# Rework of the kernel's opening: first RMS norm, forget-gate chain, early weight and bias loads, and the engine schedules around them

A Trainium2 kernel in raw Bass, reviewed for correctness before it was run.

## The reference

~~~python
import math
import jax, jax.numpy as jnp
from jax import lax
import numpy as np
D_MODEL = 1024
BATCH = 1
SEQ = 512
DEPTH = 2
N_MIXERS = 2
N_HEADS = 16
HEAD_DIM = D_MODEL // N_HEADS
ATTN_WIDTH = N_HEADS * HEAD_DIM
Q_BLOCK = 128
CONV_WIDTH = D_MODEL
CONV_TAPS = 3
PLE_DIM = 256
N_ATTN_LAYERS = (DEPTH + 1) // 2
N_CONV_LAYERS = DEPTH // 2
ATTN_IN_COLS = 4 * ATTN_WIDTH + N_HEADS
CONV_IN_COLS = 4 * CONV_WIDTH
RMS_EPS = 1e-6
kernel_name = "fox_shortconv_interleaved_hybrid"
def rmsnorm(x, g):
    xf = x.astype(jnp.float32)
    y = xf * lax.rsqrt(jnp.mean(xf * xf, axis=-1, keepdims=True) + RMS_EPS)
    return (y * g.astype(jnp.float32)).astype(x.dtype)
def fox_attention(q, k, v, log_f):
    b, s, h, dh = q.shape
    nb = s // Q_BLOCK
    scale = 1.0 / math.sqrt(dh)
    c = jnp.cumsum(log_f, axis=1)
    c_keys = jnp.transpose(c, (0, 2, 1))
    q_blocks = jnp.transpose(q.reshape(b, nb, Q_BLOCK, h, dh), (1, 0, 2, 3, 4))
    c_blocks = jnp.transpose(c.reshape(b, nb, Q_BLOCK, h), (1, 0, 3, 2))
    starts = jnp.arange(nb, dtype=jnp.int32) * Q_BLOCK
    k_pos = jnp.arange(s, dtype=jnp.int32)
    def one_block(args):
        qi, ci, start = args
        logits = jnp.einsum('bqhd,bkhd->bhqk', qi, k).astype(jnp.float32) * scale
        logits = logits + ci[..., :, None] - c_keys[:, :, None, :]
        q_pos = start + jnp.arange(Q_BLOCK, dtype=jnp.int32)
        causal = k_pos[None, :] <= q_pos[:, None]
        logits = jnp.where(causal[None, None], logits, -jnp.inf)
        probs = jax.nn.softmax(logits, axis=-1)
        return jnp.einsum('bhqk,bkhd->bqhd', probs.astype(v.dtype), v)
    out = lax.map(one_block, (q_blocks, c_blocks, starts))
    return jnp.transpose(out, (1, 0, 2, 3, 4)).reshape(b, s, h, dh)
def fox_mixer(h, w_in, b_f, w_out):
    b, s, _ = h.shape
    proj = h @ w_in
    q = proj[..., 0 * ATTN_WIDTH:1 * ATTN_WIDTH].reshape(b, s, N_HEADS, HEAD_DIM)
    k = proj[..., 1 * ATTN_WIDTH:2 * ATTN_WIDTH].reshape(b, s, N_HEADS, HEAD_DIM)
    v = proj[..., 2 * ATTN_WIDTH:3 * ATTN_WIDTH].reshape(b, s, N_HEADS, HEAD_DIM)
    z = proj[..., 3 * ATTN_WIDTH:4 * ATTN_WIDTH]
    f_logit = proj[..., 4 * ATTN_WIDTH:].astype(jnp.float32) + b_f.astype(jnp.float32)
    log_f = jax.nn.log_sigmoid(f_logit)
    o = fox_attention(q, k, v, log_f).reshape(b, s, ATTN_WIDTH)
    return (o * jax.nn.silu(z)) @ w_out
def causal_depthwise_conv(u, w):
    s = u.shape[1]
    u_pad = jnp.pad(u, ((0, 0), (CONV_TAPS - 1, 0), (0, 0)))
    y = u_pad[:, 0:s] * w[0]
    for tap in range(1, CONV_TAPS):
        y = y + u_pad[:, tap:tap + s] * w[tap]
    return y
def conv_mixer(h, w_in, conv_w, w_out):
    proj = h @ w_in
    gate_b = proj[..., 0 * CONV_WIDTH:1 * CONV_WIDTH]
    gate_c = proj[..., 1 * CONV_WIDTH:2 * CONV_WIDTH]
    h_in = proj[..., 2 * CONV_WIDTH:3 * CONV_WIDTH]
    z = proj[..., 3 * CONV_WIDTH:4 * CONV_WIDTH]
    y = gate_b * causal_depthwise_conv(gate_c * h_in, conv_w)
    return (y * jax.nn.silu(z)) @ w_out
def setup_inputs(seed: int = 0) -> dict:
    key = jax.random.key(seed)
    ks = jax.random.split(key, 16)
    f32 = jnp.float32
    d = D_MODEL
    x = jax.random.normal(ks[0], (BATCH, SEQ, d), f32)
    p = jax.random.normal(ks[1], (DEPTH, BATCH, SEQ, PLE_DIM), f32)
    attn_w_in = jax.random.normal(ks[2], (N_ATTN_LAYERS, d, ATTN_IN_COLS), f32) * d ** -0.5
    attn_b_f = jax.random.uniform(ks[3], (N_ATTN_LAYERS, N_HEADS), f32, 1.0, 4.0)
    attn_w_out = jax.random.normal(ks[4], (N_ATTN_LAYERS, ATTN_WIDTH, d), f32) * ATTN_WIDTH ** -0.5
    conv_w_in = jax.random.normal(ks[5], (N_CONV_LAYERS, d, CONV_IN_COLS), f32) * d ** -0.5
    conv_kernel = jax.random.normal(ks[6], (N_CONV_LAYERS, CONV_TAPS, CONV_WIDTH), f32) * CONV_TAPS ** -0.5
    conv_w_out = jax.random.normal(ks[7], (N_CONV_LAYERS, CONV_WIDTH, d), f32) * CONV_WIDTH ** -0.5
    norm_pre = 1.0 + 0.05 * jax.random.normal(ks[8], (DEPTH, d), f32)
    norm_post = 1.0 + 0.05 * jax.random.normal(ks[9], (DEPTH, d), f32)
    pe_norm = 1.0 + 0.05 * jax.random.normal(ks[10], (DEPTH, d), f32)
    pe_w_gate = jax.random.normal(ks[11], (DEPTH, d, d), f32) * d ** -0.5
    pe_w_proj = jax.random.normal(ks[12], (DEPTH, PLE_DIM, d), f32) * PLE_DIM ** -0.5
    return {"x": x, "p": p,
            "attn_w_in": attn_w_in, "attn_b_f": attn_b_f, "attn_w_out": attn_w_out,
            "conv_w_in": conv_w_in, "conv_kernel": conv_kernel, "conv_w_out": conv_w_out,
            "norm_pre": norm_pre, "norm_post": norm_post,
            "pe_norm": pe_norm, "pe_w_gate": pe_w_gate, "pe_w_proj": pe_w_proj}
def reference(x, p, attn_w_in, attn_b_f, attn_w_out, conv_w_in, conv_kernel, conv_w_out,
              norm_pre, norm_post, pe_norm, pe_w_gate, pe_w_proj):
    for i in range(DEPTH):
        h = rmsnorm(x, norm_pre[i])
        j = i // N_MIXERS
        if i % N_MIXERS == 0:
            y = fox_mixer(h, attn_w_in[j], attn_b_f[j], attn_w_out[j])
        else:
            y = conv_mixer(h, conv_w_in[j], conv_kernel[j], conv_w_out[j])
        x = x + rmsnorm(y, norm_post[i])
        gate = jax.nn.sigmoid(rmsnorm(x, pe_norm[i]) @ pe_w_gate[i])
        x = x + gate * (p[i] @ pe_w_proj[i])
    return x
_drawn_inputs = setup_inputs
def setup_inputs(seed=0):
    import zlib
    import numpy as np
    out = dict(_drawn_inputs(seed))
    spreads = {}
    factors = {'pe_norm': 5.23}
    for name, (base, spread) in spreads.items():
        noise = np.random.default_rng([zlib.crc32(name.encode()), seed]).standard_normal(out[name].shape)
        drawn = base * np.exp(spread * noise) if base else spread * noise
        out[name] = __import__('jax').numpy.asarray(drawn.astype(out[name].dtype))
    for name, factor in factors.items():
        out[name] = (out[name] * factor).astype(out[name].dtype)
    return out
~~~

## The kernel before

This version passed the check below.

Parts that the change does not touch are left out, as marked.

~~~python
from contextlib import ExitStack
import numpy as np
import concourse.bass as bass
from concourse import mybir
F32 = mybir.dt.float32
F32R = mybir.dt.float32r
ALU = mybir.AluOpType
ACT = mybir.ActivationFunctionType
P = 128
SEQ = 512
D = 1024
KT = D // P
TT = SEQ // P
HEADS = 16
DH = D // HEADS
PAIRS = HEADS // 2
PLE = 256
PLE_KT = PLE // P
TAPS = 3
EPS = 1e-6
MASKED = -1e30
RING = 4
RAW = 2
LOGIT_BUFS = 4
PT_STEP = (TT - 1) * P
PLE_STEPS = KT // 2
WIDE = 2
STEP_QKVZ = 0
TAIL_STEPS = 2 * (KT - 1) + PLE_STEPS
STEP_OUT = [STEP_QKVZ + 4 * PAIRS, STEP_QKVZ + 4 * PAIRS + TAIL_STEPS + 4 * KT]
STEP_PLE = [s + KT - 1 for s in STEP_OUT]
STEP_GATE = [s + PLE_STEPS for s in STEP_PLE]
STEP_CONV = STEP_OUT[0] + TAIL_STEPS
SLOT_QKVZ = 0
SLOT_OUT = [SLOT_QKVZ + 4 * PAIRS, SLOT_QKVZ + 4 * PAIRS + 6 * KT]
SLOT_GATE = [s + KT for s in SLOT_OUT]
SLOT_CONV = SLOT_GATE[0] + KT
SLOTS = SLOT_GATE[1] + KT
PLE_AFTER = [6, 8]
F_PART = 32
TR_BANKS = 3
SUM_IN_PSUM = 3
USE_V = 0
USE_T = -8
ACT_H = [0, 3 * KT]
ACT_U = [KT, 4 * KT]
ACT_G = [2 * KT, 5 * KT]
SCORE_AT = {0: 0, 1: 1, 2: 2, 3: 3, 6: 4, 7: 5, 8: 6, 9: 7}
TRANSPOSE_AT = {3: 0, 4: 1, 5: 2, 6: 3, 9: 4, 10: 5, 11: 6, 12: 7}
PV_AT = {8: 0, 13: 1}
SUM_AT = {9: 0, 14: 1}
WEIGHTS_AT = 2
V_AT = 14
GROUPS = 16
PLE_COPY_AT = {0: [1], 1: [2, 3]}
P_AT = 4
NORM_AFTER = KT - 3
BEHIND = 3
LO_TILES = 2
def wait(eng, sem, count):
    if not isinstance(count, int) or count > 0:
        eng.wait_ge(sem, count)
def stream(slot):
    return slot + sum(slot > s + after for s in SLOT_OUT for after in PLE_AFTER)
# ... lines 65 to 68 left out
def trunk(nc, xT_in, pT_in, weights, f_in, b_f_in, pre_in, post_in, pe_in, taps_in, outT):
    negc_dram = nc.dram_tensor("negc_scratch", [HEADS, SEQ], F32).ap()
    ctx = ExitStack()
    with ctx:
        def sb(name, shape, dt=F32, at=ctx):
            return at.enter_context(nc.sbuf_tensor(name, shape, dt))
        def sem(name):
            return ctx.enter_context(nc.semaphore(name))
# ... lines 77 to 96 left out
        sq = [sb(f"sq{i}", [P, SEQ], at=norms) for i in range(2)]
        acc = sb("acc", [P, SEQ], at=norms)
        ln_ms = sb("ln_ms", [P, SEQ], at=norms)
        f_part = ExitStack()
        f_raw = sb("f_raw", [P, KT, F_PART], at=f_part)
        f_w = sb("f_w", [P, KT, 2 * F_PART], F32R, f_part)
        ones_f = sb("ones_f", [HEADS, SEQ], at=f_part)
        f_half = sb("f_half", [HEADS, SEQ], at=f_part)
        f_x = [sb(f"f_x{i}", [HEADS, SEQ], at=f_part) for i in range(2)]
        f_abs = sb("f_abs", [HEADS, SEQ], at=f_part)
        f_ln = sb("f_ln", [HEADS, SEQ], at=f_part)
        f_negc = f_abs
        f_part.close()
        late = ExitStack()
        conv = ExitStack()
        cv_c = sb("cv_c", [P, SEQ], at=conv)
        cv_w = sb("cv_w", [P, TAPS - 1 + SEQ], at=conv)
        cv_y = [sb(f"cv_y{i}", [P, SEQ], at=conv) for i in range(2)]
        cv_z = sb("cv_z", [P, SEQ], at=conv)
# ... lines 116 to 145 left out
        ps_pj = [ctx.enter_context(nc.psum_tensor(f"ps_pj{i}", [P, SEQ], F32)) for i in range(2)]
        ps_sc = [ctx.enter_context(nc.psum_tensor(f"ps_sc{i}", [P, SEQ], F32)) for i in range(2)]
        ps_tr = [ctx.enter_context(nc.psum_tensor(f"ps_tr{i}", [P, SEQ], F32)) for i in range(TR_BANKS)]
        ps_o = ctx.enter_context(nc.psum_tensor("ps_o", [P, SEQ], F32))
# ... lines 150 to 158 left out
        pj_done = sem("pj_done")
        pj_free = [sem(f"pj_free{i}") for i in range(2)]
        f_hi_done = sem("f_hi_done")
        f_ready = sem("f_ready")
        f_done = sem("f_done")
        f_half_done = sem("f_half_done")
        f_self = sem("f_self")
        tr_done = sem("tr_done")
        tr_free = [sem(f"tr_free{i}") for i in range(TR_BANKS)]
        consts = sem("consts")
        ones_ready = sem("ones_ready")
        x_sq = sem("x_sq")
        x_acc = sem("x_acc")
        act_hi_done = sem("act_hi_done")
        act_ready = sem("act_ready")
        f_chain = sem("f_chain")
        f_act = sem("f_act")
        negc_stored = sem("negc_stored")
        bias_loaded = [sem(f"bias_loaded{h}") for h in range(2)]
# ... lines 178 to 232 left out
        def _(sp):
            def load_slot(slot, place):
                wait(sp, w_ready, slot - RAW + 1)
                src = weights[bass.ds(slot, 1), :, :].rearrange("o p (k c) -> p (o k) c", c=P)
                sp.dma_start(w_raw[place % RAW][:], src).then_inc(w_loaded[place % RAW], 16)
            def load_bias(a, h):
                wait(sp, logit_ready, 8 * a - 8 + 4 * h + 4)
                for i in range(TT):
                    n = (i + 1) * P
                    row = negc_dram[bass.ds(2 * a + h, 1), 0:n]
                    sp.dma_start(bias[h][:, i, 0:n], row.to_broadcast([P, n])).then_inc(bias_loaded[h], 16)
            for k in range(KT):
                sp.dma_start(xT[:, k, :], xT_in[k]).then_inc(x_loaded[k], 16)
                if k == 0:
                    sp.dma_start(g_pre[:], pre_in).then_inc(g_loaded[0], 16)
                    sp.dma_start(f_raw[:], f_in).then_inc(f_loaded, 16)
                if k == 1 or k == 3:
                    load_slot(k // 2, k // 2)
            sp.dma_start(b_f[:], b_f_in).then_inc(g_loaded[1], 16)
            for slot in range(2, 6):
                load_slot(slot, slot)
            sp.dma_start(g_post[:], post_in).then_inc(g_loaded[2], 16)
            sp.dma_start(g_pe[:], pe_in).then_inc(g_loaded[3], 16)
            sp.dma_start(taps[:], taps_in).then_inc(g_loaded[4], 16)
            sp.wait_ge(f_chain, 3)
            sp.dma_start(negc_dram, f_negc[:]).then_inc(negc_stored, 16)
            sp.wait_ge(negc_stored, 16)
            def turn(m):
                load_bias(m, 0)
                load_slot(6 + 4 * m, 6)
                load_slot(7 + 4 * m, 7)
                load_bias(m, 1)
                load_slot(8 + 4 * m, 8)
                load_slot(9 + 4 * m, 9)
            turn(0)
            with sp.Fori(1, PAIRS) as m:
                turn(m)
            after = stream(SLOT_CONV) + RAW
            for slot in range(6 + 4 * PAIRS, after):
                load_slot(slot, slot)
                if slot == 7 + 4 * PAIRS:
                    sp.wait_ge(act_ready, ACT_U[0] + KT)
                    sp.dma_start(p_in[:], pT_in[0]).then_inc(p_loaded, 16)
            with sp.Fori(0, KT) as m:
                for j in range(4):
                    load_slot(4 * m + after + j, after + j)
            sp.wait_ge(p_ready, 1)
            sp.dma_start(p_in[:], pT_in[1]).then_inc(p_loaded, 16)
            for slot in range(after + 4 * KT, stream(SLOTS)):
                load_slot(slot, slot)
            for m in range(KT):
                for i, tokens in enumerate(parts(1, m)):
                    sp.wait_ge(x_new, 3 * KT + m + i + 1)
                    sp.dma_start(outT[m, :, tokens], xT[:, m, tokens]).then_inc(stored, 16)
            sp.wait_ge(stored, 16 * (KT + 1))
        @block.gpsimd
        def _(pool):
            nc.gpsimd.memset(ident[:], 0.0).then_inc(consts, 1)
            pool.wait_ge(consts, 1)
            nc.gpsimd.affine_select(out=ident[:], in_=ident[:], compare_op=ALU.not_equal, fill=1.0, base=0,
                                    pattern=[[-1, P]], channel_multiplier=1).then_inc(consts, 1)
            nc.gpsimd.memset(mean_f[:], 1.0 / D).then_inc(consts, 1)
            nc.gpsimd.memset(future[:], 0.0).then_inc(consts, 1)
            pool.wait_ge(consts, 4)
            nc.gpsimd.affine_select(out=future[:], in_=future[:], compare_op=ALU.is_ge, fill=MASKED, base=0,
                                    pattern=[[-1, P]], channel_multiplier=1).then_inc(consts, 1)
            pool.wait_ge(consts, 5)
            def weight_lo(slot, place):
                pool.wait_ge(w_hi_done, slot + stream(place) - place + 1)
                if place in [slot + 3 for slot in SLOT_GATE]:
                    pool.wait_ge(w_ready, stream(place))
                for k in range(0, KT, LO_TILES):
                    tiles = slice(k, k + LO_TILES)
                    last = nc.gpsimd.tensor_tensor(w_lo[place % RING][:, tiles], w_raw[stream(place) % RAW][:, tiles],
                                                   w_hi[place % RING][:, tiles], ALU.subtract)
                last.then_inc(w_ready, 1)
            def mask(a, h):
                pool.wait_ge(bias_loaded[h], 64 * a + 64)
                for i in range(TT):
                    diagonal = bias[h][:, i, i * P:(i + 1) * P]
                    nc.gpsimd.tensor_tensor(diagonal, diagonal, future[:], ALU.add).then_inc(bias_ready[h], 1)
            def turn(m):
                weight_lo(3 + 4 * m, 3)
                weight_lo(4 + 4 * m, 4)
                mask(m, 0)
                weight_lo(5 + 4 * m, 5)
                weight_lo(6 + 4 * m, 6)
                mask(m, 1)
            pool.wait_ge(f_hi_done, 1)
            nc.gpsimd.tensor_tensor(f_w[:, :, F_PART:2 * F_PART], f_raw[:], f_w[:, :, 0:F_PART], ALU.subtract
                                    ).then_inc(f_ready, 1)
            for slot in range(3):
                weight_lo(slot, slot)
            with pool.Fori(0, PAIRS) as m:
                turn(m)
            weight_lo(SLOT_OUT[0] + 3, SLOT_OUT[0] + 3)
            def add_square(n):
                if n % KT > 0:
                    pool.wait_ge(sq_ready, n - n // KT)
                    pool.wait_ge(acc_done, n)
                    nc.gpsimd.tensor_tensor(acc[:], acc[:], sq[n % 2][:], ALU.add).then_inc(acc_done, 1)
            for l in range(2):
                for m in range(KT):
# ... lines 336 to 347 left out
        def _(act):
            def weight_hi(slot, place):
                position = stream(place)
                act.wait_ge(w_loaded[position % RAW], 16 * (position // RAW + 1) + (16 // RAW) * (slot - place))
                if place >= RING:
                    act.wait_ge(pj_done, last_step(place - RING) + 1 + (slot - place))
                nc.scalar.copy(w_hi[place % RING][:], w_raw[position % RAW][:]).then_inc(w_hi_done, 1)
            def ple_weight_hi(l, k):
                position = ple_stream(l, k)
                act.wait_ge(w_loaded[position % RAW], 16 * (position // RAW + 1))
                nc.scalar.copy(w_ple_hi[:, k], w_raw[position % RAW][:].rearrange("p k c -> p (k c)")
                               ).then_inc(w_hi_done, 1)
            def log_exp_tables():
                nc.scalar.preload_act_table_set("natural_log_exp_and_others")
            log_exp_tables()
            act.wait_ge(f_loaded, 16)
            nc.scalar.copy(f_w[:, :, 0:F_PART], f_raw[:]).then_inc(f_hi_done, 1)
            act.wait_ge(g_loaded[0], 16)
            for k in range(KT):
                act.wait_ge(x_loaded[k], 16)
                nc.scalar.activation(act_hi[0][:, k, :], xT[:, k, :], ACT.Copy, scale=g_pre[:, 0, k:k + 1]
                                     ).then_inc(act_hi_done, 1)
                wait(act, x_acc, k - 1)
                nc.scalar.activation(sq[k % 2][:], xT[:, k, :], ACT.Square).then_inc(x_sq, 1)
                if k % 2 == 1 and k < 4:
                    weight_hi(k // 2, k // 2)
            def norm_scale(n, out, power=-0.5):
                act.wait_ge(ms_done, n + 1)
                nc.scalar.activation(ln_ms[:], ps_o[:], ACT.Ln, bias=EPS).then_inc(ln_done, 1)
                act.wait_ge(ln_done, n + 1)
                nc.scalar.activation(out, ln_ms[:], ACT.Exp, scale=power).then_inc(rs_ready, 1)
            def norm_keep():
                nc.scalar.activation(rs[:], ln_ms[:], ACT.Exp, scale=-0.5).then_inc(rs_kept, 1)
            act.wait_ge(f_done, 1)
            nc.scalar.copy(f_half[:], ps_sc[0][F_PART:F_PART + HEADS, :]).then_inc(f_half_done, 1)
            norm_scale(0, rs[:])
            weight_hi(2, 2)
            def score_exp(u, m0, jj):
                act.wait_ge(logit_ready, count(u + 1 - 8, 8, m0, jj))
                b, n = u % LOGIT_BUFS, (u % TT + 1) * P
                nc.scalar.activation(logit[b][:, 0:n], logit[b][:, 0:n], ACT.Exp, scale=-1.0, bias=nmax[:, b:b + 1],
                                     accum_out=rsum[:, b:b + 1]).then_inc(exp_done, 1)
            def pt_round(u, m0, jj):
                n = USE_T + 9 * m0 + u
                act.wait_ge(tr_done, count(USE_T + u + 1, 9, m0, jj))
                if u % TT == 0:
                    wait(act, pv_done, count(u // TT - 2, 2, m0, jj))
                i = u % TT
                nc.scalar.copy(causal(pt_hi, i), ps_tr[n % TR_BANKS][:, 0:(i + 1) * P].rearrange("p (k c) -> p k c", c=P)
                               ).then_inc(pt_hi_done, 1)
            def head_half(h, m0, jj):
                act.wait_ge(pv_done, count(h - 1, 2, m0, jj))
                wait(act, o_free, count(h + 1 - 4, 2, m0, jj))
                own, other = slice(h * DH, h * DH + DH), slice(DH - h * DH, 2 * DH - h * DH)
                nc.scalar.copy(o_half[own, :], ps_o[other, :]).then_inc(o_half_done, 1)
            def turn(m0, jj, project, attend):
                m = m0 + 2 * jj
                b = m0 % 2
                s = STEP_QKVZ + 4 * m0
                for g in range(GROUPS):
# ... lines 408 to 411 left out
                    if g == 1 and attend:
                        act.wait_ge(pj_free[(s - 1) % 2], halved(STEP_QKVZ - 1, 4, m0, jj) + 1)
                        nc.scalar.activation(z_tanh[:], scaled[1][:], ACT.Tanh, scale=0.5
                                             ).then_inc(z_tanh_done, 1)
                    if g in (4, 5) and project:
                        h = g - 4
                        act.wait_ge(pj_free[s % 2], halved(STEP_QKVZ, 4, m0, jj) + 1)
                        for r in range(2):
                            last = nc.scalar.copy(q_hi[b][h][r * DH:r * DH + DH, :], scaled[0][h * DH:h * DH + DH, :])
                        last.then_inc(q_hi_done, 1)
                    if g == 8 and project:
                        act.wait_ge(pj_free[(s + 1) % 2], halved(STEP_QKVZ + 1, 4, m0, jj) + 1)
                        for h in range(2):
                            own = slice(h * DH, h * DH + DH)
                            last = nc.scalar.copy(k_st[b][h][own, :], scaled[1][own, :])
                        last.then_inc(k_hi_done, 1)
                    if g == WEIGHTS_AT and not project:
                        weight_hi(SLOT_OUT[0] + 3, SLOT_OUT[0] + 3)
                    if g % 4 == WEIGHTS_AT and project:
                        weight_hi(count(3 + g // 4, 4, m0, jj), 3 + 4 * m0 + g // 4)
                    if not attend and g == 3:
                        act.wait_ge(f_chain, 1)
                        nc.scalar.activation(f_ln[:], f_abs[:], ACT.Exp, scale=-1.0).then_inc(f_act, 1)
                        act.wait_ge(f_act, 1)
                        nc.scalar.activation(f_ln[:], f_ln[:], ACT.Ln, bias=1.0).then_inc(f_act, 1)
                        nc.scalar.preload_act_table(ACT.Tanh)
                    if attend and g in SUM_AT:
                        head_half(SUM_AT[g], m0, jj)
                    if g == V_AT and project:
                        n = USE_V
                        act.wait_ge(tr_done, count(USE_V + 1, 9, m0, jj))
                        wait(act, pv_done, count(0, 2, m0, jj))
                        dst = v_st[:].rearrange("p t (a b c) -> p t a b c", a=2, c=DH)
                        src = ps_tr[n % TR_BANKS][:].rearrange("p (t h c) -> p t h c", h=2, c=DH)
                        for h in range(2):
                            last = nc.scalar.copy(dst[:, :, h, h, :], src[:, :, h, :])
                        last.then_inc(v_hi_done, 1)
                    if attend and g == GROUPS - 1:
                        act.wait_ge(u_ready, m)
                        nc.scalar.copy(act_hi[1][:, bass.ds(m - 1, 1), :], o_u[:].rearrange("p (o c) -> p o c", o=1)
                                       ).then_inc(act_hi_done, 1)
            turn(0, 0, True, False)
            turn(1, 0, True, True)
            with act.Fori(0, (PAIRS - 2) // 2) as jj:
# ... lines 456 to 458 left out
            def square(n, src):
                if n == 2 * KT:
                    act.wait_ge(g_scaled, WIDE + 1)
                    nc.scalar.activation(ps_wide[:], src, ACT.Square).then_inc(acc_done, 1)
                elif n % KT == 0:
                    act.wait_ge(ms_done, n // KT + 1)
                    nc.scalar.activation(acc[:], src, ACT.Square).then_inc(acc_done, 1)
                else:
                    wait(act, acc_done, n - 1)
                    nc.scalar.activation(sq[n % 2][:], src, ACT.Square).then_inc(sq_ready, 1)
            for l in range(2):
                a_g, a_h = act_hi[l], act_hi[1 - l]
# ... lines 471 to 473 left out
                for m in range(KT):
# ... lines 475 to 482 left out
                    if m == 0:
                        act.wait_ge(g_loaded[2], 16)
                    last = nc.scalar.activation(yT[:, m, :], bank[:], ACT.Copy, scale=g_post[:, l, m:m + 1])
                    if m != WIDE:
# ... lines 487 to 494 left out
                norm_scale(3 * l + 1, ps_o[:])
                act.wait_ge(g_loaded[3], 16)
                def ple_copy(m):
                    s = STEP_PLE[l] + m
                    act.wait_ge(pj_done, s + 1)
                    nc.scalar.copy(pleT[:, m, :], ps_pj[s % 2][:]).then_inc(pj_free[s % 2], 1)
                ple_copy(0)
                for m in range(KT):
# ... lines 503 to 510 left out
                def gate_copy(m):
                    wait(act, g_scaled, (WIDE + 1) * l)
                    s = STEP_GATE[l] + m
                    act.wait_ge(pj_done, s + 1)
                    nc.scalar.copy(g_raw[m][:], ps_pj[s % 2][:]).then_inc(pj_free[s % 2], 1)
                def gate_weight(m):
                    if m < KT + 3 * (l == 0):
                        weight_hi(SLOT_GATE[l] + m, SLOT_GATE[l] + m)
                gate_copy(0)
                gate_copy(1)
                norm_scale(3 * l + 2, ps_o[:])
                nc.scalar.preload_act_table(ACT.Tanh)
                gate_weight(4)
                def gate_next(m):
                    if l == 0 and m >= 0:
                        act.wait_ge(x_new, KT + m + 1)
                        nc.scalar.activation(a_h[:, m, :], xT[:, m, :], ACT.Copy, scale=g_pre[:, 1, m:m + 1]
                                             ).then_inc(act_hi_done, 1)
                        square(2 * KT + m, xT[:, m, :])
# ... lines 530 to 547 left out
                if l == 0:
# ... lines 549 to 551 left out
                    with act.Fori(0, KT) as m:
# ... lines 553 to 556 left out
                        act.wait_ge(pj_free[sz % 2], sz // 2 + 1 + 2 * m)
                        nc.scalar.activation(cv_t[:], cv_z[:], ACT.Tanh, scale=0.5).then_inc(cz_tanh, 1)
                        act.wait_ge(cv_self, 6 * m + 6)
                        nc.scalar.copy(act_hi[0][:, bass.ds(m, 1), :], cv_z[:].rearrange("p (o c) -> p o c", o=1)
                                       ).then_inc(act_hi_done, 1)
        @block.vector
        def _(dve):
            nc.vector.memset(ones_f[:], 1.0).then_inc(ones_ready, 1)
            for k in range(KT):
                dve.wait_ge(act_hi_done, k + 1)
                nc.vector.scalar_tensor_tensor(act_lo[0][:, k, :], xT[:, k, :], g_pre[:, 0, k:k + 1],
                                               act_hi[0][:, k, :], ALU.mult, ALU.subtract
                                               ).then_inc(act_ready, 1)
                dve.wait_ge(x_sq, k + 1)
                if k == 0:
                    nc.vector.tensor_copy(acc[:], sq[0][:]).then_inc(x_acc, 1)
                else:
                    dve.wait_ge(x_acc, k)
                    nc.vector.tensor_tensor(acc[:], acc[:], sq[k % 2][:], ALU.add).then_inc(x_acc, 1)
            dve.wait_ge(f_half_done, 1)
            nc.vector.tensor_tensor(f_x[0][:], ps_sc[0][0:HEADS, :], f_half[:], ALU.add).then_inc(f_self, 1)
            dve.wait_ge(rs_ready, 1)
            def f_logits():
                dve.wait_ge(f_self, 1)
                nc.vector.tensor_tensor(f_x[1][:], f_x[0][:], rs[0:HEADS, :], ALU.mult).then_inc(f_self, 1)
                dve.wait_ge(g_loaded[1], 16)
                dve.wait_ge(f_self, 2)
                nc.vector.tensor_scalar(f_x[0][:], f_x[1][:], b_f[:], None, ALU.add).then_inc(f_self, 1)
                dve.wait_ge(f_self, 3)
                nc.vector.scalar_tensor_tensor(f_abs[:], f_x[0][:], -1.0, f_x[0][:], ALU.mult, ALU.max
                                               ).then_inc(f_chain, 1)
            def f_sums():
                dve.wait_ge(f_act, 2)
                nc.vector.scalar_tensor_tensor(f_x[1][:], f_x[0][:], 0.0, f_ln[:], ALU.min, ALU.subtract
                                               ).then_inc(f_chain, 1)
                dve.wait_ge(ones_ready, 1)
                dve.wait_ge(f_chain, 2)
                nc.vector.tensor_tensor_scan(f_negc[:], ones_f[:], f_x[1][:], 0.0, ALU.mult, ALU.subtract
                                             ).then_inc(f_chain, 1)
            def score_logits(u, m0, jj):
                h, i, b, n = u // TT, u % TT, u % LOGIT_BUFS, (u % TT + 1) * P
                dve.wait_ge(sc_done, count(u + 1 - 8, 8, m0, jj))
                if i == 0:
                    dve.wait_ge(bias_ready[h], count(0, 4, m0, jj))
                if u >= LOGIT_BUFS:
                    dve.wait_ge(tr_done, count(USE_T + u - 4 + 1, 9, m0, jj))
                else:
                    wait(dve, tr_done, count(USE_T - 9 + u + 4 + 1, 9, m0, jj))
                nc.vector.memset(gap[:, b:b + 1], 0.0)
                nc.vector.tensor_tensor_reduce(out=logit[b][:, 0:n], in0=ps_sc[u % 2][:, 0:n], in1=bias[h][:, i, 0:n],
# ... lines 607 to 615 left out
            def pt_rest(u, m0, jj):
                n, i = USE_T + 9 * m0 + u, u % TT
                dve.wait_ge(pt_hi_done, count(u + 1 - 8, 8, m0, jj))
                nc.vector.tensor_tensor(causal(pt_lo, i), ps_tr[n % TR_BANKS][:, 0:(i + 1) * P].rearrange("p (k c) -> p k c", c=P),
                                        causal(pt_hi, i), ALU.subtract).then_inc(tr_free[n % TR_BANKS], 1)
            def head_sum(h, m0, jj):
                dve.wait_ge(o_half_done, count(h - 1, 2, m0, jj))
                own = slice(h * DH, h * DH + DH)
                nc.vector.tensor_tensor(o_u[own, :], ps_o[own, :], o_half[own, :], ALU.add).then_inc(o_free, 1)
            def turn(m0, jj, project, attend):
                m = m0 + 2 * jj
                b = m0 % 2
                s = STEP_QKVZ + 4 * m0
                def scale(j):
                    bank = (s + j) % 2
                    dve.wait_ge(pj_done, count(STEP_QKVZ + j + 1, 4, m0, jj))
                    nc.vector.scalar_tensor_tensor(scaled[j % 2][:], ps_pj[bank][:], DH ** -0.5 if j == 0 else 1.0,
                                                   rs[:], ALU.mult, ALU.mult).then_inc(pj_free[bank], 1)
                for g in range(GROUPS):
                    if g == 0 and attend:
                        scale(-1)
                    if g == 4 and project:
                        scale(0)
                    if g == 4 and not attend:
                        f_logits()
                        scale(1)
                        f_sums()
                    if g == 8 and project and attend:
                        scale(1)
                    if g == 12 and project:
                        dve.wait_ge(q_lo_done, m + 1)
                        scale(2)
                    if attend and g - 1 in SCORE_AT:
                        normalise(SCORE_AT[g - 1], m0, jj)
# ... lines 650 to 711 left out
            for l in range(2):
# ... lines 713 to 794 left out
                with dve.Fori(0, KT) as m:
# ... lines 796 to 807 left out
                    nc.vector.scalar_tensor_tensor(cv_y[1][:], cv_w[:, 1:1 + SEQ], taps[:, 1, bass.ds(m, 1)],
                                                   cv_y[0][:], ALU.mult, ALU.add).then_inc(cv_self, 1)
                    dve.wait_ge(cv_self, 6 * m + 2)
                    nc.vector.scalar_tensor_tensor(cv_y[0][:], cv_w[:, 0:SEQ], taps[:, 0, bass.ds(m, 1)],
                                                   cv_y[1][:], ALU.mult, ALU.add).then_inc(cv_self, 1)
                    dve.wait_ge(cv_self, 6 * m + 3)
                    dve.wait_ge(pj_done, 4 * m + s[2] + 1)
# ... lines 815 to 817 left out
                    dve.wait_ge(rs_kept, 2)
                    nc.vector.tensor_tensor(cv_z[:], bank[3][:], rs[:], ALU.mult).then_inc(pj_free[s[3] % 2], 1)
                    dve.wait_ge(cz_tanh, m + 1)
                    nc.vector.scalar_tensor_tensor(cv_t[:], cv_t[:], 1.0, cv_z[:], ALU.add, ALU.mult
# ... lines 822 to 825 left out
                    dve.wait_ge(cv_self, 6 * m + 5)
                    nc.vector.tensor_tensor(cv_z[:], cv_y[1][:], cv_t[:], ALU.mult).then_inc(cv_self, 1)
                    dve.wait_ge(act_hi_done, m + ACT_U[1] + 1)
                    tile = bass.ds(m, 1)
                    nc.vector.tensor_tensor(act_lo[0][:, tile, :], cv_z[:].rearrange("p (o c) -> p o c", o=1),
                                            act_hi[0][:, tile, :], ALU.subtract).then_inc(act_ready, 1)
        @block.tensor
        def _(pe):
            def products(bank, place, a, ks, first, last, w=None, tokens=slice(0, SEQ)):
                for k in ks:
                    w_h = w_hi[place % RING][:, k, :] if w is None else w[k][0]
# ... lines 837 to 842 left out
            act0, act1 = (act_hi[0], act_lo[0]), (act_hi[1], act_lo[1])
            def transposes(n, tiles):
                for t, tile in enumerate(tiles):
                    last = nc.tensor.transpose(ps_tr[n % TR_BANKS][:, t * P:(t + 1) * P], tile, ident[:])
                last.then_inc(tr_done, 1)
            def norm_mean(n):
                if n == 0:
                    pe.wait_ge(consts, 3)
                    pe.wait_ge(x_acc, KT)
                else:
                    pe.wait_ge(acc_done, KT * n)
                nc.tensor.matmul(ps_o[:], mean_f[:], acc[:], start=True, stop=True).then_inc(ms_done, 1)
            pe.wait_ge(f_ready, 1)
            for k in range(KT + BEHIND):
                if k < KT:
                    pe.wait_ge(act_ready, k + 1)
                    nc.tensor.matmul(ps_sc[0][0:2 * F_PART, :], f_w[:, k, :], act_hi[0][:, k, :], start=k == 0,
                                     stop=False)
                    end = nc.tensor.matmul(ps_sc[0][0:2 * F_PART, :], f_w[:, k, :], act_lo[0][:, k, :], start=False,
                                           stop=k == KT - 1)
                    if k == KT - 1:
                        end.then_inc(f_done, 1)
                if k == KT + BEHIND - 1:
                    norm_mean(0)
                if k >= BEHIND:
                    if k == BEHIND:
                        pe.wait_ge(w_ready, SLOT_QKVZ + 1)
                    end = products(ps_pj[STEP_QKVZ % 2], SLOT_QKVZ, act0, [k - BEHIND], 0, KT - 1)
            end.then_inc(pj_done, 1)
            pe.wait_ge(w_ready, SLOT_QKVZ + 2)
            for k in range(KT):
                end = products(ps_pj[(STEP_QKVZ + 1) % 2], SLOT_QKVZ + 1, act0, [k], 0, KT - 1)
            end.then_inc(pj_done, 1)
            def turn(m0, jj, project, attend):
                b = m0 % 2
                for g in range(GROUPS):
                    j = g // 4
                    s = STEP_QKVZ + 4 * m0 + j
                    if attend and g in TRANSPOSE_AT:
                        u = TRANSPOSE_AT[g]
                        pe.wait_ge(prob_ready, count(u + 1 - 8, 8, m0, jj))
                        wait(pe, tr_free[(USE_T + u) % TR_BANKS], tr_uses(USE_T + u, m0, jj))
                        transposes(USE_T + u, [logit[u % LOGIT_BUFS][:, k * P:(k + 1) * P] for k in range(u % TT + 1)])
                    if g == V_AT and project:
                        sv = STEP_QKVZ + 4 * m0 + 2
                        pe.wait_ge(pj_free[sv % 2], halved(STEP_QKVZ + 2, 4, m0, jj) + 1)
                        wait(pe, tr_free[USE_V % TR_BANKS], tr_uses(USE_V, m0, jj))
                        transposes(USE_V, [scaled[0][:, t * P:(t + 1) * P] for t in range(TT)])
                    if attend and g in SCORE_AT:
                        u = SCORE_AT[g]
                        h, i = u // TT, u % TT
                        if g == 0:
                            pe.wait_ge(qk_ready, count(0, 1, m0, jj))
                        if m0 == 1 and g == 0:
                            pe.wait_ge(f_chain, 1)
                        wait(pe, logit_ready, count(u - 8 - 1, 8, m0, jj))
                        queries, keys = slice(i * P, (i + 1) * P), slice(0, (i + 1) * P)
                        nc.tensor.matmul(ps_sc[u % 2][:, keys], q_hi[1 - b][h][:, queries], k_st[1 - b][h][:, keys],
                                         start=True, stop=False)
                        nc.tensor.matmul(ps_sc[u % 2][:, keys], q_lo[1 - b][h][:, queries], k_st[1 - b][h][:, keys],
                                         start=False, stop=True).then_inc(sc_done, 1)
                    if project and (m0 > 0 or j >= 2):
                        if g % 4 == 0:
                            pe.wait_ge(w_ready, count(SLOT_QKVZ + j + 1, 4, m0, jj))
                            wait(pe, pj_free[s % 2], halved(STEP_QKVZ + j, 4, m0, jj))
                        k = 2 * (g % 4)
                        end = products(ps_pj[s % 2], s, act0, [k, k + 1], 0, KT - 1)
                        if g % 4 == 3:
                            end.then_inc(pj_done, 1)
                    elif not project and g < 2 * (KT - 1):
                        j, k = g // (KT - 1), g % (KT - 1)
                        s = STEP_OUT[0] + j
                        if k == 0:
                            pe.wait_ge(w_ready, SLOT_OUT[0] + j + 1)
                            pe.wait_ge(pj_free[s % 2], s // 2)
                        if j == 0:
                            pe.wait_ge(act_ready, ACT_U[0] + k + 1)
                        products(ps_pj[s % 2], SLOT_OUT[0] + j, act1, [k], 0, KT - 1)
                    if attend and g in PV_AT:
                        h = PV_AT[g]
                        n = USE_T + 4 * h + 3
                        pe.wait_ge(tr_free[n % TR_BANKS], tr_uses(n, m0, jj) + 1)
                        wait(pe, o_free, count(h - 2, 2, m0, jj))
                        for k in range(TT):
                            cols = slice(k * PT_STEP + k * P, k * PT_STEP + SEQ)
# ... lines 928 to 938 left out
            def weights_ready(slot, more=0):
                pe.wait_ge(w_ready, stream(slot) + 1 + more)
            def step(s, slot, a, tiles, tokens_in_turn=(slice(0, SEQ),), between={}):
                weights_ready(slot)
# ... lines 943 to 1024 left out
def kernel(**inputs):
# ... lines 1026 to 1044 left out
    args = [nc.dram_tensor(name, v.shape, mybir.dt.from_np(v.dtype), kind="ExternalInput").ap()
            for name, v in arrays.items()]
    out = nc.dram_tensor("out_0", (KT, P, SEQ), F32, kind="ExternalOutput").ap()
# ... lines 1048 to 1051 left out
~~~

## The change

The change shortens the start of the kernel. The mean square of x is summed on TensorE from per-tile squares that ScalarE and VectorE share, instead of through one serial accumulator. The forget-gate chain moves ahead of the first head pair and is cut to Abs, Exp and Ln on ScalarE plus one add/min and one scan on VectorE, so the negated cumulative sum reaches DRAM sooner and both bias tiles load earlier. TensorE is warmed with dummy matmuls, the first projection runs its high-weight products before its low-weight ones, and a few weight conversions shift to where ScalarE has slack.

~~~diff
--- before.py
+++ after.py
@@ -54,9 +54,10 @@
 GROUPS = 16
 PLE_COPY_AT = {0: [1], 1: [2, 3]}
 P_AT = 4
 NORM_AFTER = KT - 3
-BEHIND = 3
+PAIRED = 6
+WARM = 11
 LO_TILES = 2
 def wait(eng, sem, count):
     if not isinstance(count, int) or count > 0:
         eng.wait_ge(sem, count)
@@ -99,14 +100,15 @@
         ln_ms = sb("ln_ms", [P, SEQ], at=norms)
         f_part = ExitStack()
         f_raw = sb("f_raw", [P, KT, F_PART], at=f_part)
         f_w = sb("f_w", [P, KT, 2 * F_PART], F32R, f_part)
-        ones_f = sb("ones_f", [HEADS, SEQ], at=f_part)
+        f_min = sb("f_min", [HEADS, SEQ], at=f_part)
         f_half = sb("f_half", [HEADS, SEQ], at=f_part)
         f_x = [sb(f"f_x{i}", [HEADS, SEQ], at=f_part) for i in range(2)]
         f_abs = sb("f_abs", [HEADS, SEQ], at=f_part)
         f_ln = sb("f_ln", [HEADS, SEQ], at=f_part)
         f_negc = f_abs
+        x_sq = [sb(f"x_sq{k}", [P, SEQ], at=f_part) for k in range(KT)]
         f_part.close()
         late = ExitStack()
         conv = ExitStack()
         cv_c = sb("cv_c", [P, SEQ], at=conv)
@@ -161,15 +163,17 @@
         f_hi_done = sem("f_hi_done")
         f_ready = sem("f_ready")
         f_done = sem("f_done")
         f_half_done = sem("f_half_done")
-        f_self = sem("f_self")
+        f_sum = sem("f_sum")
+        f_scaled = sem("f_scaled")
+        f_floor = sem("f_floor")
         tr_done = sem("tr_done")
         tr_free = [sem(f"tr_free{i}") for i in range(TR_BANKS)]
         consts = sem("consts")
-        ones_ready = sem("ones_ready")
-        x_sq = sem("x_sq")
-        x_acc = sem("x_acc")
+        x_sq_act = sem("x_sq_act")
+        x_sq_dve = sem("x_sq_dve")
+        x_pair = sem("x_pair")
         act_hi_done = sem("act_hi_done")
         act_ready = sem("act_ready")
         f_chain = sem("f_chain")
         f_act = sem("f_act")
@@ -245,27 +249,31 @@
                 sp.dma_start(xT[:, k, :], xT_in[k]).then_inc(x_loaded[k], 16)
                 if k == 0:
                     sp.dma_start(g_pre[:], pre_in).then_inc(g_loaded[0], 16)
                     sp.dma_start(f_raw[:], f_in).then_inc(f_loaded, 16)
-                if k == 1 or k == 3:
-                    load_slot(k // 2, k // 2)
+                if k == 1:
+                    load_slot(0, 0)
             sp.dma_start(b_f[:], b_f_in).then_inc(g_loaded[1], 16)
-            for slot in range(2, 6):
+            for slot in range(1, 4):
                 load_slot(slot, slot)
+            sp.wait_ge(f_chain, 1)
+            sp.dma_start(negc_dram, f_negc[:]).then_inc(negc_stored, 16)
+            sp.wait_ge(negc_stored, 16)
+            load_bias(0, 0)
+            load_slot(4, 4)
+            load_bias(0, 1)
             sp.dma_start(g_post[:], post_in).then_inc(g_loaded[2], 16)
             sp.dma_start(g_pe[:], pe_in).then_inc(g_loaded[3], 16)
             sp.dma_start(taps[:], taps_in).then_inc(g_loaded[4], 16)
-            sp.wait_ge(f_chain, 3)
-            sp.dma_start(negc_dram, f_negc[:]).then_inc(negc_stored, 16)
-            sp.wait_ge(negc_stored, 16)
+            for slot in range(5, 10):
+                load_slot(slot, slot)
             def turn(m):
                 load_bias(m, 0)
                 load_slot(6 + 4 * m, 6)
                 load_slot(7 + 4 * m, 7)
                 load_bias(m, 1)
                 load_slot(8 + 4 * m, 8)
                 load_slot(9 + 4 * m, 9)
-            turn(0)
             with sp.Fori(1, PAIRS) as m:
                 turn(m)
             after = stream(SLOT_CONV) + RAW
             for slot in range(6 + 4 * PAIRS, after):
@@ -320,8 +328,9 @@
                 mask(m, 1)
             pool.wait_ge(f_hi_done, 1)
             nc.gpsimd.tensor_tensor(f_w[:, :, F_PART:2 * F_PART], f_raw[:], f_w[:, :, 0:F_PART], ALU.subtract
                                     ).then_inc(f_ready, 1)
+            pool.wait_ge(act_ready, KT - 1)
             for slot in range(3):
                 weight_lo(slot, slot)
             with pool.Fori(0, PAIRS) as m:
                 turn(m)
@@ -366,12 +375,13 @@
             for k in range(KT):
                 act.wait_ge(x_loaded[k], 16)
                 nc.scalar.activation(act_hi[0][:, k, :], xT[:, k, :], ACT.Copy, scale=g_pre[:, 0, k:k + 1]
                                      ).then_inc(act_hi_done, 1)
-                wait(act, x_acc, k - 1)
-                nc.scalar.activation(sq[k % 2][:], xT[:, k, :], ACT.Square).then_inc(x_sq, 1)
-                if k % 2 == 1 and k < 4:
-                    weight_hi(k // 2, k // 2)
+                if k % 2 == 0 or k >= PAIRED:
+                    nc.scalar.activation(x_sq[k][:], xT[:, k, :], ACT.Square).then_inc(x_sq_act, 1)
+                if k == 1:
+                    weight_hi(0, 0)
+            weight_hi(1, 1)
             def norm_scale(n, out, power=-0.5):
                 act.wait_ge(ms_done, n + 1)
                 nc.scalar.activation(ln_ms[:], ps_o[:], ACT.Ln, bias=EPS).then_inc(ln_done, 1)
                 act.wait_ge(ln_done, n + 1)
@@ -380,9 +390,17 @@
                 nc.scalar.activation(rs[:], ln_ms[:], ACT.Exp, scale=-0.5).then_inc(rs_kept, 1)
             act.wait_ge(f_done, 1)
             nc.scalar.copy(f_half[:], ps_sc[0][F_PART:F_PART + HEADS, :]).then_inc(f_half_done, 1)
             norm_scale(0, rs[:])
+            act.wait_ge(g_loaded[1], 16)
+            act.wait_ge(f_scaled, 1)
+            nc.scalar.activation(f_abs[:], f_x[1][:], ACT.Abs, bias=b_f[:]).then_inc(f_act, 1)
+            act.wait_ge(f_act, 1)
+            nc.scalar.activation(f_ln[:], f_abs[:], ACT.Exp, scale=-1.0).then_inc(f_act, 1)
+            act.wait_ge(f_act, 2)
+            nc.scalar.activation(f_ln[:], f_ln[:], ACT.Ln, bias=1.0).then_inc(f_act, 1)
             weight_hi(2, 2)
+            nc.scalar.preload_act_table(ACT.Tanh)
             def score_exp(u, m0, jj):
                 act.wait_ge(logit_ready, count(u + 1 - 8, 8, m0, jj))
                 b, n = u % LOGIT_BUFS, (u % TT + 1) * P
                 nc.scalar.activation(logit[b][:, 0:n], logit[b][:, 0:n], ACT.Exp, scale=-1.0, bias=nmax[:, b:b + 1],
@@ -426,16 +444,10 @@
                             last = nc.scalar.copy(k_st[b][h][own, :], scaled[1][own, :])
                         last.then_inc(k_hi_done, 1)
                     if g == WEIGHTS_AT and not project:
                         weight_hi(SLOT_OUT[0] + 3, SLOT_OUT[0] + 3)
-                    if g % 4 == WEIGHTS_AT and project:
+                    if g % 4 == WEIGHTS_AT and project and (attend or g != V_AT):
                         weight_hi(count(3 + g // 4, 4, m0, jj), 3 + 4 * m0 + g // 4)
-                    if not attend and g == 3:
-                        act.wait_ge(f_chain, 1)
-                        nc.scalar.activation(f_ln[:], f_abs[:], ACT.Exp, scale=-1.0).then_inc(f_act, 1)
-                        act.wait_ge(f_act, 1)
-                        nc.scalar.activation(f_ln[:], f_ln[:], ACT.Ln, bias=1.0).then_inc(f_act, 1)
-                        nc.scalar.preload_act_table(ACT.Tanh)
                     if attend and g in SUM_AT:
                         head_half(SUM_AT[g], m0, jj)
                     if g == V_AT and project:
                         n = USE_V
@@ -445,8 +457,10 @@
                         src = ps_tr[n % TR_BANKS][:].rearrange("p (t h c) -> p t h c", h=2, c=DH)
                         for h in range(2):
                             last = nc.scalar.copy(dst[:, :, h, h, :], src[:, :, h, :])
                         last.then_inc(v_hi_done, 1)
+                        if not attend:
+                            weight_hi(3 + g // 4, 3 + g // 4)
                     if attend and g == GROUPS - 1:
                         act.wait_ge(u_ready, m)
                         nc.scalar.copy(act_hi[1][:, bass.ds(m - 1, 1), :], o_u[:].rearrange("p (o c) -> p o c", o=1)
                                        ).then_inc(act_hi_done, 1)
@@ -517,11 +531,11 @@
                     if m < KT + 3 * (l == 0):
                         weight_hi(SLOT_GATE[l] + m, SLOT_GATE[l] + m)
                 gate_copy(0)
                 gate_copy(1)
+                gate_weight(4)
                 norm_scale(3 * l + 2, ps_o[:])
                 nc.scalar.preload_act_table(ACT.Tanh)
-                gate_weight(4)
                 def gate_next(m):
                     if l == 0 and m >= 0:
                         act.wait_ge(x_new, KT + m + 1)
                         nc.scalar.activation(a_h[:, m, :], xT[:, m, :], ACT.Copy, scale=g_pre[:, 1, m:m + 1]
@@ -560,40 +574,29 @@
                         nc.scalar.copy(act_hi[0][:, bass.ds(m, 1), :], cv_z[:].rearrange("p (o c) -> p o c", o=1)
                                        ).then_inc(act_hi_done, 1)
         @block.vector
         def _(dve):
-            nc.vector.memset(ones_f[:], 1.0).then_inc(ones_ready, 1)
             for k in range(KT):
                 dve.wait_ge(act_hi_done, k + 1)
                 nc.vector.scalar_tensor_tensor(act_lo[0][:, k, :], xT[:, k, :], g_pre[:, 0, k:k + 1],
                                                act_hi[0][:, k, :], ALU.mult, ALU.subtract
                                                ).then_inc(act_ready, 1)
-                dve.wait_ge(x_sq, k + 1)
-                if k == 0:
-                    nc.vector.tensor_copy(acc[:], sq[0][:]).then_inc(x_acc, 1)
-                else:
-                    dve.wait_ge(x_acc, k)
-                    nc.vector.tensor_tensor(acc[:], acc[:], sq[k % 2][:], ALU.add).then_inc(x_acc, 1)
+                if k % 2 == 1 and k < PAIRED:
+                    nc.vector.tensor_tensor(x_sq[k][:], xT[:, k, :], xT[:, k, :], ALU.mult).then_inc(x_sq_dve, 1)
+                    dve.wait_ge(x_sq_act, k // 2 + 1)
+                    dve.wait_ge(x_sq_dve, k // 2 + 1)
+                    nc.vector.tensor_tensor(x_sq[k][:], x_sq[k - 1][:], x_sq[k][:], ALU.add).then_inc(x_pair, 1)
             dve.wait_ge(f_half_done, 1)
-            nc.vector.tensor_tensor(f_x[0][:], ps_sc[0][0:HEADS, :], f_half[:], ALU.add).then_inc(f_self, 1)
+            nc.vector.tensor_tensor(f_x[0][:], ps_sc[0][0:HEADS, :], f_half[:], ALU.add).then_inc(f_sum, 1)
             dve.wait_ge(rs_ready, 1)
-            def f_logits():
-                dve.wait_ge(f_self, 1)
-                nc.vector.tensor_tensor(f_x[1][:], f_x[0][:], rs[0:HEADS, :], ALU.mult).then_inc(f_self, 1)
-                dve.wait_ge(g_loaded[1], 16)
-                dve.wait_ge(f_self, 2)
-                nc.vector.tensor_scalar(f_x[0][:], f_x[1][:], b_f[:], None, ALU.add).then_inc(f_self, 1)
-                dve.wait_ge(f_self, 3)
-                nc.vector.scalar_tensor_tensor(f_abs[:], f_x[0][:], -1.0, f_x[0][:], ALU.mult, ALU.max
-                                               ).then_inc(f_chain, 1)
-            def f_sums():
-                dve.wait_ge(f_act, 2)
-                nc.vector.scalar_tensor_tensor(f_x[1][:], f_x[0][:], 0.0, f_ln[:], ALU.min, ALU.subtract
-                                               ).then_inc(f_chain, 1)
-                dve.wait_ge(ones_ready, 1)
-                dve.wait_ge(f_chain, 2)
-                nc.vector.tensor_tensor_scan(f_negc[:], ones_f[:], f_x[1][:], 0.0, ALU.mult, ALU.subtract
-                                             ).then_inc(f_chain, 1)
+            dve.wait_ge(f_sum, 1)
+            nc.vector.tensor_tensor(f_x[1][:], f_x[0][:], rs[0:HEADS, :], ALU.mult).then_inc(f_scaled, 1)
+            dve.wait_ge(g_loaded[1], 16)
+            dve.wait_ge(f_scaled, 1)
+            nc.vector.tensor_scalar(f_min[:], f_x[1][:], b_f[:], 0.0, ALU.add, ALU.min).then_inc(f_floor, 1)
+            dve.wait_ge(f_floor, 1)
+            dve.wait_ge(f_act, 3)
+            nc.vector.tensor_tensor_scan(f_negc[:], f_ln[:], f_min[:], 0.0, ALU.add, ALU.subtract).then_inc(f_chain, 1)
             def score_logits(u, m0, jj):
                 h, i, b, n = u // TT, u % TT, u % LOGIT_BUFS, (u % TT + 1) * P
                 dve.wait_ge(sc_done, count(u + 1 - 8, 8, m0, jj))
                 if i == 0:
@@ -635,13 +638,9 @@
                     if g == 0 and attend:
                         scale(-1)
                     if g == 4 and project:
                         scale(0)
-                    if g == 4 and not attend:
-                        f_logits()
-                        scale(1)
-                        f_sums()
-                    if g == 8 and project and attend:
+                    if g == 8 and project:
                         scale(1)
                     if g == 12 and project:
                         dve.wait_ge(q_lo_done, m + 1)
                         scale(2)
@@ -845,30 +844,38 @@
                 for t, tile in enumerate(tiles):
                     last = nc.tensor.transpose(ps_tr[n % TR_BANKS][:, t * P:(t + 1) * P], tile, ident[:])
                 last.then_inc(tr_done, 1)
             def norm_mean(n):
-                if n == 0:
-                    pe.wait_ge(consts, 3)
-                    pe.wait_ge(x_acc, KT)
-                else:
-                    pe.wait_ge(acc_done, KT * n)
+                pe.wait_ge(acc_done, KT * n)
                 nc.tensor.matmul(ps_o[:], mean_f[:], acc[:], start=True, stop=True).then_inc(ms_done, 1)
+            pe.wait_ge(consts, 3)
+            for _ in range(WARM):
+                nc.tensor.matmul(ps_tr[1][:, 0:P], mean_f[:], mean_f[:], start=True, stop=True)
             pe.wait_ge(f_ready, 1)
-            for k in range(KT + BEHIND):
-                if k < KT:
-                    pe.wait_ge(act_ready, k + 1)
-                    nc.tensor.matmul(ps_sc[0][0:2 * F_PART, :], f_w[:, k, :], act_hi[0][:, k, :], start=k == 0,
-                                     stop=False)
-                    end = nc.tensor.matmul(ps_sc[0][0:2 * F_PART, :], f_w[:, k, :], act_lo[0][:, k, :], start=False,
-                                           stop=k == KT - 1)
-                    if k == KT - 1:
-                        end.then_inc(f_done, 1)
-                if k == KT + BEHIND - 1:
-                    norm_mean(0)
-                if k >= BEHIND:
-                    if k == BEHIND:
-                        pe.wait_ge(w_ready, SLOT_QKVZ + 1)
-                    end = products(ps_pj[STEP_QKVZ % 2], SLOT_QKVZ, act0, [k - BEHIND], 0, KT - 1)
+            for k in range(KT):
+                pe.wait_ge(act_ready, k + 1)
+                nc.tensor.matmul(ps_sc[0][0:2 * F_PART, :], f_w[:, k, :], act_hi[0][:, k, :], start=k == 0, stop=False)
+                end = nc.tensor.matmul(ps_sc[0][0:2 * F_PART, :], f_w[:, k, :], act_lo[0][:, k, :], start=False,
+                                       stop=k == KT - 1)
+                if k == KT - 1:
+                    end.then_inc(f_done, 1)
+                if k >= PAIRED:
+                    pe.wait_ge(x_sq_act, PAIRED // 2 + k - PAIRED + 1)
+                elif k % 2 == 1:
+                    pe.wait_ge(x_pair, k // 2 + 1)
+                if k >= PAIRED or k % 2 == 1:
+                    end = nc.tensor.matmul(ps_o[:], mean_f[:], x_sq[k][:], start=k == 1, stop=k == KT - 1)
+            end.then_inc(ms_done, 1)
+            bank = ps_pj[STEP_QKVZ % 2]
+            pe.wait_ge(w_hi_done, SLOT_QKVZ + 1)
+            for k in range(KT):
+                w_h = w_hi[SLOT_QKVZ % RING][:, k, :]
+                nc.tensor.matmul(bank[:], w_h, act_hi[0][:, k, :], start=k == 0, stop=False)
+                nc.tensor.matmul(bank[:], w_h, act_lo[0][:, k, :], start=False, stop=False)
+            pe.wait_ge(w_ready, SLOT_QKVZ + 1)
+            for k in range(KT):
+                end = nc.tensor.matmul(bank[:], w_lo[SLOT_QKVZ % RING][:, k, :], act_hi[0][:, k, :], start=False,
+                                       stop=k == KT - 1)
             end.then_inc(pj_done, 1)
             pe.wait_ge(w_ready, SLOT_QKVZ + 2)
             for k in range(KT):
                 end = products(ps_pj[(STEP_QKVZ + 1) % 2], SLOT_QKVZ + 1, act0, [k], 0, KT - 1)
@@ -893,9 +900,9 @@
                         h, i = u // TT, u % TT
                         if g == 0:
                             pe.wait_ge(qk_ready, count(0, 1, m0, jj))
                         if m0 == 1 and g == 0:
-                            pe.wait_ge(f_chain, 1)
+                            pe.wait_ge(f_sum, 1)
                         wait(pe, logit_ready, count(u - 8 - 1, 8, m0, jj))
                         queries, keys = slice(i * P, (i + 1) * P), slice(0, (i + 1) * P)
                         nc.tensor.matmul(ps_sc[u % 2][:, keys], q_hi[1 - b][h][:, queries], k_st[1 - b][h][:, keys],
                                          start=True, stop=False)
~~~

## The check

The check is the build for the chip, then a run in the instruction-level simulator with its race detector on. The run must end, and the outputs must be finite and agree with the reference within bounds. The ways it can end:

A. it passes
B. a data race: two accesses to the same memory (SBUF, PSUM or DRAM) that nothing orders, a PSUM bank conflict among them
C. a semaphore race: a wait that different increments can meet, or an increment or clear that is not ordered with a wait and can change what the wait sees
D. deadlock or hang: instructions wait on each other for ever, whether the build finds the cycle, the simulator stops, or the run times out
E. NaN or inf turns up in an output or on the way
F. wrong values: finite, but they differ from the reference by more than the check allows
G. a read of memory that was never written or still holds another tile's data, or an access out of bounds
H. the build refuses the kernel: no space, an operand or instruction that the hardware rules do not allow, or a check of the builder such as low-precision accumulation
I. the chip stops the program with an error

## The review, before the run

**Squares and first mean.** ScalarE increments `x_sq_act` for k = 0, 2, 4, 6, 7, reaching 1 to 5.
- VectorE handles k = 1, 3, 5. It waits `x_sq_act` 1, 2, 3 and its own `x_sq_dve`, then adds in place and raises `x_pair`.
- TensorE waits `x_pair` 1, 2, 3 for k = 1, 3, 5, and `PAIRED // 2 + k - PAIRED + 1` = 4, 5 for k = 6, 7.
- Tiles 1, 3, 5, 6, 7 together hold all eight squares. `start=k == 1` and `stop=k == KT - 1` bracket them.
- The groups in `ps_o` and `ps_sc[0]` interleave but sit in different banks. By the Trainium skill's PSUM page, a group's opening matmul clears bits only in its own bank, so neither group disturbs the other.
- At k = 7 the gate matmul carries `f_done`. `end` is then rebound to the mean matmul, so `ms_done` lands on the right instruction.

**Warm-up.** The matmuls read `mean_f` after `consts` 3, which is its memset. They write `ps_tr[1]`, which nobody reads before TensorE itself overwrites it in turn 1.

**Gate chain.**
- Order is `f_half_done` → `f_sum` → `f_scaled`, with `rs_ready` in between. After that come Abs, Exp, Ln (`f_act` 1, 2, 3) and `f_floor`.
- The scan waits `f_floor` and `f_act` 3, so writing `f_negc` over `f_abs` follows the Exp that reads it.
- The old scan computed ones·state − log_f. The new one computes (f_ln + state) − f_min. With log_f = min(f, 0) − ln(1 + e^−|f|), this is the same sum.
- Abs needs no table of its own: the skill's ScalarE page lists it among the fillers present in every set.

**`ps_sc[0]` reuse.** TensorE now waits `f_sum` instead of `f_chain`. `f_sum` rides on the VectorE read of the bank, and that read waited for ScalarE's copy. `f_sum` does not cover ScalarE's Ln read of `ps_o`. That read is covered because `scale(0)` follows `rs_ready` on VectorE and TensorE waits `pj_free` before continuing.

**First projection.** The w_hi products wait `w_hi_done` 1, and the w_lo products wait `w_ready` 1. One start, one stop. `w_hi[0]` is rewritten only after `pj_done` 1.

**Loads and deadlock.**
- Slots 0 to 3 need at most `w_ready` 2, which needs `weight_hi(1, 1)` and Pool's `act_ready` 7 wait. Neither depends on the gate chain.
- `f_chain` 1 needs nothing past slot 1.
- Slot 4 needs `w_ready` 3, hence `weight_hi(2, 2)`, which needs slot 2, already loaded.
- Slots 5 to 9 need `w_ready` 4 to 8. Slot 9 needs the low part of slot 7, converted in turn 1 after Pool's `mask(0, 1)`, whose bias was loaded earlier.
- The `Fori(1, PAIRS)` loop then finds the same counts as before.

**Moved conversions.**
- `weight_hi(6, 6)` now follows the V copy in turn 0. The transposes behind that copy need step 2 and stand behind the first step 3 products, which need slot 3; none of these needs `weight_hi(6, 6)`, so there is no cycle. `w_loaded[0]` must be 64, from slots 0, 2, 4, 6.
- `gate_weight(4)` before `norm_scale` recycles the weight slot of gate step 0, and `gate_copy(1)` has already waited for the step after it. Its load needs earlier low parts, and nothing visible ties those to that norm.
- `scale(1)` at g == 8 in turn 0 matches the pattern of later turns.

**Least trusted: the `x_sq` memory.** Eight 2 KiB rows per partition are appended to `f_part`, taking it from 15 to 31 KiB. `f_part` is closed at once, so later allocations overlap it, and their list is not shown.
- The old members keep their offsets, with `f_min` taking the place of `ones_f`.
- The last read of `x_sq` is before `ms_done`, and therefore before `rs_ready`, `f_chain` and every visible attention write. Bias DMAs wait for `negc_stored`.
- Only a buffer written at the very start, such as `future`, could collide if it were placed in the overlay. The peak size could also grow. The visible code suggests neither.

**Numerics.** Squares, means and sums stay F32; only the summation order changes.

Chances: A 82%, B 6%, C 1%, D 3%, E 1%, F 2%, G 1%, H 4%, I 0%.

Forecast: A

## The result

The version passed the check. It also gave the right result on a Trainium2 chip.

## Why

The version passed the check and gave the right result on the chip. The lines below account for that. None of the slips named here was run.

**Squares and the first mean.** ScalarE raises `x_sq_act` for k = 0, 2, 4, 6, 7, so it ends at 5.
- VectorE pairs k = 1, 3, 5. It waits `dve.wait_ge(x_sq_act, k // 2 + 1)` and its own `x_sq_dve`, then adds in place and raises `x_pair`.
- TensorE waits `x_pair` 1, 2, 3, then `x_sq_act` 4 and 5. Tiles 1, 3, 5, 6, 7 hold all eight squares between them.
- Dropping the `x_sq_dve` wait would leave a same-engine read after write with nothing to order it (not run).

**Accumulation flags.** The first mean matmul is at k = 1, and its flag is `start=k == 1`. With `k == 0` no matmul of the group would start it, so it would add to whatever the bank's written-bits allowed (not run). The gate group, interleaved with it, is in `ps_sc[0]` and the mean group is in `ps_o`. A start clears bits only in its own bank.

**Gate chain.** The scan runs after `f_floor` 1 and `f_act` 3.
- `f_negc` is the same buffer as `f_abs`, which Exp reads. Exp is the second `f_act` increment, so 3 covers it and also the finished `f_ln`. A wait of 1 would let the scan overwrite Exp's input (not run).
- The sum is unchanged except for rounding. The old scan subtracted `min(f, 0) - ln(1 + e^-|f|)`. The new one adds `f_ln` and subtracts `f_min`.

**Reuse of `ps_sc[0]` and `ps_o`.** TensorE's first scores wait `f_sum` 1. That increment sits on VectorE's read of the bank, which itself waited for ScalarE's copy through `f_half_done`. ScalarE's Ln read of `ps_o` precedes `rs_ready`. VectorE waits for `rs_ready` before `scale(0)`, and TensorE waits for the resulting `pj_free`.

**Removed `n == 0` branch.** `norm_mean` is now reached only through `acc_done`. The first mean still gives one `ms_done`, so `ms_done` keeps its numbering for the later waits.

**Split first projection.** The w_hi products need `w_hi_done` 1, which is ScalarE's first increment of it. The w_lo products need `w_ready` 1. There is one start and one stop. Without the second wait, w_lo could be read before Pool wrote it (not run).

**Load order.** In SP's code slots 1 to 3 come before `sp.wait_ge(f_chain, 1)`.
- ScalarE's `weight_hi(1, 1)` comes before the gate chain and needs slot 1, which SP issues without a wait.
- Slots 2 and 3 need `w_ready` 1 and 2, which Pool reaches after `act_ready` 7.
- ScalarE's `weight_hi(2, 2)` follows ScalarE's part of the chain, and slot 4, which needs it, follows SP's wait.
- Had slot 1 been placed after the `f_chain` wait, ScalarE would stand at `weight_hi(1, 1)`, the copy behind `f_half_done` would not run, and SP would wait for ever (not run).
- Slot 9 needs `w_ready` 8, the low part of slot 7. Pool makes it in turn 1, after both masks of turn 0, and their bias loads come before slot 5.

**`x_sq` memory.** Eight rows of 2 KiB take `f_part` from 15 to 31 KiB per partition, in space that is released at once for later tensors. The reads of `x_sq` end before `ms_done`, and the visible attention writes to SBUF come after `rs_ready`.

**Not settled.** Of the allocations that can overlay `f_part`, only the conv tensors `cv_c`, `cv_w`, `cv_y` and `cv_z` are printed and the rest are in lines left out, so the absence of a collision rests on the simulator run with its race detector, not on a printed line. No timing is shown, so the effect of the `WARM` matmuls and of the reordering on speed is unknown.

## On a chip

A simulator pass leaves open whether the chip has `ACT.Abs` in the table set active at that point. The Trainium skill's page on ScalarE activation LUTs says that a function missing from the active set gives wrong values without a fault, and it lists abs as a filler in every set. The chip run reported above gave the right result, and beyond that nothing is shown.

## The review in hindsight

The forecast was right. The counting decided it: "TensorE waits `x_pair` 1, 2, 3 for k = 1, 3, 5, and `PAIRED // 2 + k - PAIRED + 1` = 4, 5 for k = 6, 7", together with the load order traced slot by slot. Both match the code.

The review put least trust in the `x_sq` memory and could close it only by order in time, from the last read through `ms_done` and `rs_ready`. That was a fair limit, since the overlaying allocations other than the conv tensors are left out.

One small gap is that it did not mention the removed `n == 0` branch of `norm_mean`. The lines close it quickly: the new `end.then_inc(ms_done, 1)` still gives one increment, and `square` still waits `ms_done` before its first write to `acc`.

## What to carry to other kernels

When a serial accumulator becomes an accumulation group on TensorE, check three things: which trip issues the first matmul, that its start flag names that trip, and that neither its start nor that of a group interleaved with it falls in a bank and quadrant where the other is open. When a wait is moved to an earlier semaphore, find the last reader of each buffer it guarded and confirm that the new increment comes after that read, or that another wait covers it. When loads move ahead of a chain, list each load's wait and each conversion that satisfies it in code order, and make sure none of them stands behind the chain it feeds.
